# A change to a kernel

A Trainium2 kernel in raw Bass. Each change is traced through the code before it is run; then its result is given, and at the end why.

## The inputs

From the reference program:

~~~python
D_MODEL = 1024
BATCH = 1
SEQ = 512
DEPTH = 2
DEC_BATCH = 8
DEC_SEQ = 8
PAST_LEN = 256
PAGE_SIZE = 128
N_A = DEPTH // 2
N_B = DEPTH - N_A
CONV_W = 31
N_HEADS = 16
N_KV = 4
GROUP = N_HEADS // N_KV
HEAD_DIM = D_MODEL // N_HEADS
KV_W = N_KV * HEAD_DIM
Q_W = N_HEADS * HEAD_DIM
L_CMP = 32
STRIDE = 16
CMP_R = L_CMP // STRIDE
CMP_HID = 2 * HEAD_DIM
L_SEL = 64
TOP_N = 16
WINDOW = 512
Q_BLK = 128
D_FF = (8 * D_MODEL + 3 * 256 - 1) // (3 * 256) * 256
N_MOD = 6 * DEPTH + 4
EPS = 1e-6
FORCE = 1e3
NEG = -1e30
kernel_name = 'yoco_conformer_nsa_decoder_step'
~~~

The reference program's inputs, by name, type and shape:

~~~text
x_prompt: float32 [1, 512, 1024]
x_sample: float32 [8, 8, 1024]
cache_kv: float32 [20, 128, 4, 4, 64]
page_table: int32 [8, 2]
state_win: float32 [8, 256, 2, 4, 64]
state_conv: float32 [1, 8, 30, 1024]
c_prompt: float32 [1, 1024]
c_sample: float32 [8, 1024]
w_ada: float32 [1024, 16384]
b_ada: float32 [16384]
norm_g: float32 [2, 2, 1024]
conv_w_pw1: float32 [1, 1024, 2048]
conv_b_pw1: float32 [1, 2048]
conv_w_dw: float32 [1, 31, 1024]
conv_b_dw: float32 [1, 1024]
conv_ln_g: float32 [1, 1024]
conv_ln_b: float32 [1, 1024]
conv_w_pw2: float32 [1, 1024, 1024]
ffn_w_up: float32 [2, 1024, 5632]
ffn_w_down: float32 [2, 2816, 1024]
kv_norm_g: float32 [1024]
w_kv: float32 [1024, 1536]
w_cmp1: float32 [2, 32, 64, 128]
w_cmp2: float32 [2, 128, 64]
pe_cmp: float32 [2, 32, 64]
nsa_w_in: float32 [1, 1024, 1072]
nsa_w_o: float32 [1, 1024, 1024]
final_norm_g: float32 [1024]
~~~

## The kernel

This version passes the check below. Parts that the changes do not touch are left out, as marked.

~~~python
from contextlib import ExitStack
import concourse.bass as bass
from concourse import mybir
F32 = mybir.dt.float32
F32R = mybir.dt.float32r
I32 = mybir.dt.int32
ACT = mybir.ActivationFunctionType
ALU = mybir.AluOpType
AX = mybir.AxisListType
P = 128
D = 1024
DC = D // P
TP = 512
NB, NT = 8, 8
TS = NB * NT
T = TP + TS
HT = T // 2
CW = 31
# ... lines 19 to 21 left out
NH, NKV, G, HD = 16, 4, 4, 64
LC, ST = 32, 16
NCP = (TP - LC) // ST + 1
PAST = 256
NCS = (PAST + NT - LC) // ST + 1
PG = 128
NPG = PAST // PG
EPS = 1e-6
SCALE = HD ** -0.5
NKS = PAST + TS
FAR = 1e32
SLOPES = [2.0 ** (-8.0 * (h + 1) / NH) for h in range(NH)]
R_NG, R_B1, R_BDW, R_LNG, R_LNB, R_KVG, R_FING, R_PE, R_END = 0, 32, 48, 56, 64, 72, 80, 88, 120
NORMS = [(R_NG, 0, 1), (R_NG + 8, 3, 4), (R_KVG, 12, 13), (R_NG + 16, 6, 7), (R_NG + 24, 9, 10), (R_FING, 14, 15)]
STAT_OF = [0, 1, 2, 2, 3, 4]
GATES = [2, 5, 5, 8, 11, 11]
UNITS = []
for _j in range(DC):
    UNITS += [("pw1", 0, DC, _j * P, P), ("pw1", 0, DC, D + _j * P, P)]
# ... lines 41 to 46 stand in the diff
        for p in range(FHC):
            out += [(f"up{layer}", 0, DC, hf * FH + p * P, P), (f"up{layer}", 0, DC, FF + hf * FH + p * P, P)]
        out += [(f"down{layer}", hf * FH, FHC, m * P, P) for m in range(DC)]
    return out
# ... lines 51 to 55 left out
UNITS += [("in", 0, DC, _m * P, P) for _m in range(DC)] + [("in", 0, DC, D, 3 * NH)]
# ... lines 57 to 62 left out
STEPS = (CW + 3) // 4
RING = 3
LOOP_PAIRS = 3
LOOPS = FHC // LOOP_PAIRS
assert 2 * LOOP_PAIRS % RING == 0
STRIP = 512
N_STRIP = 16 * D // STRIP
# ... lines 70 to 77 stand in the diff
SMP_FRONT = [2, 6, 7, 9, 10, 11, 12, 13]
SMP_BACK = [3, 8, 8, 10, 12, 12, 14, 15]
def KVI(n):
    return PROMPTS[n]
# ... lines 82 to 140 left out
def build(nc, a, o, c):
    ctx = ExitStack()
    with ctx:
        sems = {}
        def S(name):
            if name not in sems:
                sems[name] = ctx.enter_context(nc.semaphore(name))
            return sems[name]
        base = [(nc.sbuf_base + 31) // 32 * 32]
        def at(name, shape, off, dt=F32):
            return nc.alloc_sbuf_tensor_at(name, shape, dt, offset=off)
        def place(name, shape, dt=F32):
# ... lines 153 to 166 left out
        sqb = at("sqb", [P, DC, T], rH)
# ... lines 168 to 173 left out
        u_s = at("u_s", [P, DC, CW - 1 + NT, NB], rF + DC * (CW - 1 + TP) * 4)
        y = at("y", [P, DC, T], rF + (DC * (CW - 1 + TP) + DC * NB * (CW - 1 + NT)) * 4)
        assert DC * (CW - 1 + TP) + DC * NB * (CW - 1 + NT) + DC * T <= 2 * FHC * T
        us4 = at("us4", [P, 4, (CW - 1 + NT) * NB], rF + (DC * (CW - 1 + TP) + DC * NB * (CW - 1 + NT) + DC * T) * 4)
        assert (DC * (CW - 1 + TP) + DC * NB * (CW - 1 + NT) + DC * T + 4 * NB * (CW - 1 + NT)) <= 2 * FHC * T
        rows0 = at("rows0", [P, 5, P], rF + DC * (CW - 1 + TP) * 4 + DC * NB * (CW - 1 + NT) * 4)
# ... lines 180 to 217 left out
        assert o3 + 1312 <= rA + RING_ADA * 4 * STRIP * 4
# ... lines 219 to 230 left out
        r = at("r", [P, T], rR2)
        oTs = at("oTs", [P, DC, TS], rR2)
        rMu = region(T * 4)
        mu = at("mu", [P, T], rMu)
# ... lines 235 to 240 stand in the diff
        stage = at("stage", [P, 2, D], rG)
        P2 = at("P2", [P, 8, 2 * NKV, TP // 16], rG)
        vc_s = at("vc_s", [NCS, NB, NKV, HD], rG)
        taps4 = at("taps4", [P, 2, 4, STEPS, 32], rG)
        ident = place("ident", [P, P])
        ones = place("ones", [P, P])
        vT = place("vT", [P, R_END])
        wdT = place("wdT", [P, CW * DC])
# ... lines 249 to 252 left out
        sel = place("sel", [P, 1 + NB])
        sel32 = place("sel32", [P, 32])
        wd4 = place("wd4", [P, 4, STEPS, DC])
        peb = place("peb", [P, 2])
        acoef = place("acoef", [P, DC, 1 + NB])
        epst = place("epst", [P, 1])
# ... lines 259 to 261 left out
        tmask = place("tmask", [P, NT])
# ... lines 263 to 270 left out
        assert base[0] <= nc.sbuf_usable_end, (base[0], nc.sbuf_usable_end)
        ps = ctx.enter_context(nc.psum_tensor("ps", [P, 8, 512], F32))
        def tile(u, w=P):
            s = 2 * (u % RING)
            return ps[0:w, s:s + 2, 0:HT]
# ... lines 276 to 282 stand in the diff
        stats0 = ps[:, 4:6, 0:HT]
        raw_in = [S(f"raw_in{i}") for i in range(RING)]
        hi_ready, lo_ready = S("hi_ready"), S("lo_ready")
        tile_done, tile_free = S("tile_done"), S("tile_free")
        ada_in = [S(f"ada_in{i}") for i in range(3)]
        ada_used, ada_row, ada_tr, ada_ev = S("ada_used"), S("ada_row"), S("ada_tr"), S("ada_ev")
# ... lines 289 to 294 left out
        def load_unit(sp, u, shift=0):
            name, r0, K, c0, w = UNITS[u]
            slot = u % RING
            src = W[name][r0:r0 + K * P, :].rearrange("(c p) n -> p c n", p=P)
            sp.dma_start(raw[:, slot, 0:K, 0:w], src[:, :, bass.ds(c0 + shift, w)]).then_inc(raw_in[slot], 16)
        def load_ada(sp, n):
            if n >= RING_ADA:
                sp.wait_ge(ada_used, n - RING_ADA + 1)
            c0, k0 = n // 2 * STRIP, n % 2 * 4
            sp.dma_start(ada[:, n % RING_ADA], wada[:, k0:k0 + 4, c0:c0 + STRIP]).then_inc(ada_in[n % RING_ADA], 16)
        SPLIT_AHEAD = 3
# ... lines 306 to 310 left out
        win_rows = a["state_win"].rearrange("b (q e) t h d -> b q e (t h d)", e=2)
# ... lines 312 to 314 left out
        wss = o["win_sample"].rearrange("b s t h d -> b s (t h d)")
        CMP_PLAN = {0: [], 1: [], 2: [("bias", 0), ("turn", 0), ("turn", 1)], 3: [("turn", 2), ("turn", 3)],
# ... lines 317 to 324 left out
                mine = [b for b in range(NB) if TURN[("s_oturn", b, 0)] % 2 == par]
                if mine:
                    turned(eng, ("s_oturn", mine[-1], 0))
        block = ctx.enter_context(nc.Block())
# ... lines 329 to 357 stand in the diff
                load_ada(sp, n_ada)
                n_ada += 1
            u_next = RING
            for u in range(U_PW2):
                sp.wait_ge(lo_ready, u_next - RING + 1)
                load_unit(sp, u_next)
                u_next += 1
                for _k in range(2 * STRIP_PLAN[u]):
# ... lines 366 to 371 stand in the diff
                    sp.wait_ge(lo_ready, u_next - RING + 1)
                    load_unit(sp, u_next)
                    u_next += 1
            for layer in range(2):
                if layer:
                    plain(U_WO)
                    for b in range(NB):
                        if b < 2:
                            sp.wait_ge(tile_done, U_WO)
                        elif b == 2:
                            sp.wait_ge(S("gs_dve"), 2)
                            sp.wait_ge(S("pt_pe"), TURN[("p_gates", 0, 0)] + 1)
                        else:
                            sp.wait_ge(S("s_pv"), b - 2)
                        for pg in range(NPG):
                            page = sp.value_load(pgt[0:1, b * NPG + pg:b * NPG + pg + 1], min_val=0,
                                                 max_val=a["cache_kv"].shape[0] - 1)
                            n = PG // 2
                            sp.dma_start(Cs[b % 3][pg * n:(pg + 1) * n],
                                         page_rows[bass.ds(page, 1), :, :, 512:1024].rearrange("n q e f -> (n q) e f"))\
                                .then_inc(S(f"s_in{b % 3}"), 16)
                        sp.dma_start(Cw[b % 3][:], win_rows[b]).then_inc(S(f"s_in{b % 3}"), 16)
                    sp.wait_ge(S("s_pv"), NB)
                    plain(U_WO + RING)
                for hf in range(2):
# ... lines 397 to 399 left out
                    with sp.Fori(0, LOOPS) as i:
                        for k in range(n):
                            sp.wait_ge(lo_ready, i * n + (u0 + k - RING + 1))
# ... lines 403 to 407 left out
        def _(pool):
            def load_rows(bk):
                if bk >= 5:
                    pool.wait_ge(S("xi_pe"), bk - 4)
# ... lines 412 to 415 left out
                else:
                    src = a["state_conv"].rearrange("l b t d -> (l b t) d")[120 * (bk - 5):120 * (bk - 4), :]
                pool.dma_start(rows_in(bk), src).then_inc(S(f"xi_in{ROW_BUF[bk]}"), 16)
            for bk in range(5):
                load_rows(bk)
            nc.gpsimd.memset(ones[:], 1.0).then_inc(S("const"), 1)
            nc.gpsimd.memset(epst[:], EPS).then_inc(S("const"), 1)
            nc.gpsimd.memset(cpad[:], 0.0).then_inc(S("const"), 1)
            nc.gpsimd.memset(u_p[:, :, 0:CW - 1], 0.0).then_inc(S("const"), 1)
            for bk in range(5, 7):
                load_rows(bk)
            pool.dma_start(pgt[:], a["page_table"].rearrange("b n -> (b n)").unsqueeze(0)).then_inc(S("pg_in"), 16)
            nc.gpsimd.memset(wd4[:], 0.0).then_inc(S("wd4"), 1)
            pool.wait_ge(S("xi_pe"), 7)
            pool.wait_ge(S("wd4"), 1)
            nc.gpsimd.memset(us4[96:P, :, (CW - 4 + NT) * NB:], 0.0).then_inc(S("wd4"), 1)
            pool.wait_ge(S("wd4"), 2)
            pool.wait_ge(S("vec_dve"), 4 + 16)
            for j in range(DC):
                if j >= 2:
# ... lines 436 to 453 stand in the diff
            pool.dma_start(distc[:], c["distc"]).then_inc(S("cb_in"), 16)
            pool.dma_start(maskc[:], c["maskc"]).then_inc(S("cb_in"), 16)
            pool.dma_start(tmask[:], c["tmask"]).then_inc(S("cb_in"), 16)
            pool.dma_start(tabc[:], c["tabc"]).then_inc(S("cb_in"), 16)
# ... lines 458 to 478 left out
            pool.wait_ge(S("st_ck"), sums_done(2))
            pool.dma_start(dist[:], c["dist"]).then_inc(S("dist_in"), 16)
            pool.wait_ge(S("hp_pe"), 3)
            pool.wait_ge(tile_free, U_KV + 10)
            for par in range(2):
                pool.dma_start(Ksw[64 * par:64 * par + 64], kvT[64 - 64 * par:128 - 64 * par, 0:4, 0:TP]).then_inc(S("ksw_in"), 16)
            for tb in range(5):
# ... lines 486 to 490 left out
                else:
                    pool.dma_start(kvs, stage[0:TS, 0, :]).then_inc(S("kv_out0"), 16)
                    pool.wait_ge(S("rt_ev"), 5 * tb + 5)
                    for b in range(NB):
                        pool.dma_start(wss[b, PAST:PAST + NT, :], winst[NT * b:NT * b + NT, 0, :]).then_inc(S("win_out"), 16)
# ... lines 496 to 522 left out
            pool.wait_ge(S("thru"), 32)
        @block.scalar
        def _(act):
            A = nc.scalar.activation
            def split_hi(u, ub=None):
# ... lines 528 to 537 left out
                    act.wait_ge(tile_done, i * n + (u - RING + 1))
                A(wh[:, u % RING, 0:K, 0:w], raw[:, u % RING, 0:K, 0:w], ACT.Copy).then_inc(hi_ready, 1)
            def strip_out(s_, turned):
                if s_ is not None:
# ... lines 542 to 548 stand in the diff
                        q = 4 * turned + k
                        A(mods[:, q, :], ps[:, 7, 16 * k:16 * k + 9], ACT.Identity, bias=badaT[:, q:q + 1]).then_inc(ada_ev, 1)
            def root(st):
                act.wait_ge(S("st_tb"), st)
                A(scrap[:], epst[:], ACT.Sqrt).then_inc(S("st_tb"), 1)
                act.wait_ge(S("st_ck"), sums_done(st))
                A(halves(r[:]), stats if st else stats0, ACT.Sqrt, scale=1.0 / D, bias=epst[:]).then_inc(S("st_rms"), 1)
            def square(st, m):
                act.wait_ge(x_upd, DC * {1: 0, 2: 2, 3: 3, 4: 5}[st] + m + 1)
                if m >= 2:
                    act.wait_ge(S("st_add"), 6 * (st - 1) + max(m - 2, 1))
                A(t2[:, m % 2, :], x[:, m, :], ACT.Square).then_inc(S("st_sq"), 1)
            def norm_hi(k):
                sh = NORMS[k][1]
                if k == 3:
                    act.wait_ge(tile_done, U_IN)
                if k < 5:
                    act.wait_ge(S("n_s"), 3 * k + 3)
                    A(Hh[:, :, TP:T], fs[:], ACT.Copy).then_inc(S("n_hi"), 1)
                for cc in range(DC):
                    act.wait_ge(S("n_t"), DC * k + cc + 1)
# ... lines 570 to 575 stand in the diff
            act.wait_ge(S("const"), 4)
            A(cpad[:, :, 0:1 + NB], ps[:, 6, 0:72].rearrange("p (b k) -> p k b", k=DC), ACT.Copy).then_inc(S("vec_act"), 1)
            def block_out(bk):
                act.wait_ge(S("xi_pe"), bk + 1)
                n = xi_rows[bk]
                src = ps[:, 2 * ROW_BANK[bk] + 1, 0:4 * n].rearrange("p (c t) -> p c t", c=4)
                if bk < 5:
                    dst = x[:, 4:8, bk * P:bk * P + n]
                else:
                    dst = u_s[:, 4:8, 0:CW - 1, 4 * (bk - 5):4 * (bk - 4)].rearrange("p c t b -> p c b t")
                    src = src.rearrange("p c (b t) -> p c b t", b=4)
                A(dst, src, ACT.Copy).then_inc(S("xi_act"), 1)
            def square0(c0, c1):
                for cc in range(c0, c1):
# ... lines 590 to 612 stand in the diff
                  ACT.Identity, bias=vT[:, R_BDW + j:R_BDW + j + 1]).then_inc(S("cs_ev"), 1)
            s_ = STRIPS_FIRST + 1
            for j in range(DC):
                for k in range(2):
                    u = 2 * j + k
                    if u == 1 or STRIP_PLAN[u] > 1:
                        strip_out(s_, s_ - 1)
                        s_ += 1
                    if k == 1:
                        act.wait_ge(tile_done, u + 1)
                        if j >= 2:
                            act.wait_ge(tile_free, 2 * (j - 1))
                        else:
                            act.wait_ge(S("n_lo"), 9)
                        A(halves(t2[:, j % 2, :]), tile(u), ACT.Sigmoid,
                          bias=vT[:, R_B1 + DC + j:R_B1 + DC + j + 1]).then_inc(S("sig"), 1)
                    split_hi(u + SPLIT_AHEAD)
                    if STRIP_PLAN[u]:
                        strip_out(s_, s_ - 1)
# ... lines 632 to 640 stand in the diff
            act.wait_ge(S("cr_ev"), 2)
# ... lines 642 to 660 stand in the diff
            def ffn(layer):
                act.wait_ge(S("n_lo"), 9 * (2 if layer == 0 else 5))
                for hf in range(2):
                    u0 = U_FFN[layer] + hf * F_UNITS
                    q0 = (2 * layer + hf) * FHC
                    for p in range(FHC):
# ... lines 667 to 669 left out
                        split_hi(ua + SPLIT_AHEAD)
                        if q >= 2:
                            act.wait_ge(S("ff_lo"), q - 1)
                        A(halves(t), tile(ua), ACT.Silu).then_inc(S("ff_silu"), 1)
                        split_hi(ua + 1 + SPLIT_AHEAD)
                        act.wait_ge(tile_free, ua + 2)
                        A(ah[:, p, :], t, ACT.Copy).then_inc(S("ff_hi"), 1)
                    for m in range(DC):
                        split_hi(u0 + 2 * FHC + m + SPLIT_AHEAD)
# ... lines 679 to 685 left out
            def cmp_turn(b):
# ... lines 687 to 689 left out
                A(CPv[:, :, b % 4].rearrange("p f h n -> p h n f"),
                  ps[:, 7, :].rearrange("p (h n f) -> p h n f", h=NKV, f=8), ACT.Copy).then_inc(S("cp_act"), 1)
            def cmp_hidden(g2):
                n = 4 * NKV * NCS
                for t in range(2):
# ... lines 695 to 698 left out
                    A(dst, ps[:, 6 + t, 0:n], ACT.Silu, bias=peb[:, t:t + 1]).then_inc(S("hc"), 1)
            def cmp_bias():
                act.wait_ge(S("hp_pe"), 1)
                A(peb[:], ps[:, 6, 0:2], ACT.Copy).then_inc(S("hc"), 1)
                act.wait_ge(S("hc"), 1)
            def cmp_prompt():
                for t in range(2):
                    act.wait_ge(S("hp_pe"), 2 + t)
                    A(t2[:, 0, P * t:P * t + G * NCP], ps[:, 6 + t, 0:G * NCP], ACT.Silu, bias=peb[:, t:t + 1]).then_inc(S("hc"), 1)
# ... lines 708 to 720 left out
            def rows_out(k):
# ... lines 722 to 727 left out
                if g3 == 0 and tb == 0:
                    act.wait_ge(S("cr_out"), 16 * (1 + NT))
                dst = stage[0:n, tb % 2, 512 * g3:512 * g3 + 512] if g3 < 2 else winst[0:n, tb % 2, :]
                A(dst, src, ACT.Copy).then_inc(S("rt_ev"), 1)
                if g3:
                    A(vrow[0:n, tb, g3 - 1].rearrange("p h d -> p (h d)"), src[:, 256:512], ACT.Copy).then_inc(S("rt_ev"), 1)
# ... lines 734 to 754 left out
            def evacuate(m):
# ... lines 756 to 759 left out
                if what == "turn":
                    if freed(m):
                        act.wait_ge(S("pv"), freed(m))
                    K = NCP if x_ == 0 else P
# ... lines 764 to 823 left out
            for tb in range(5):
# ... lines 825 to 828 left out
                A(stage[0:n, tb % 2, 512:1024], ps[0:n, 2 * (tb % 3) + 1, :], ACT.Copy).then_inc(S("fe_act"), 1)
        @block.vector
        def _(dve):
            V = nc.vector
            def split_lo(u):
                if u >= NU:
                    return
                K, w = UNITS[u][2], UNITS[u][4]
                dve.wait_ge(hi_ready, u + 1)
                V.tensor_tensor(wl[:, u % RING, 0:K, 0:w], raw[:, u % RING, 0:K, 0:w],
                                wh[:, u % RING, 0:K, 0:w].bitcast(F32), ALU.subtract).then_inc(lo_ready, 1)
            def norm(k):
                g0, sh, sc = NORMS[k]
# ... lines 842 to 846 left out
                dve.wait_ge(ada_ev, 2 * max(4 * (sh + 1), 4 * (sc + 1)))
                V.scalar_tensor_tensor(acoef[:], mods[:, sc * DC:(sc + 1) * DC, :], 1.0,
                                       vT[:, g0:g0 + DC].unsqueeze(2).to_broadcast([P, DC, 1 + NB]),
                                       ALU.add, ALU.mult).then_inc(S("n_a"), 1)
# ... lines 851 to 865 left out
                V.tensor_tensor(f4, f4, per_seq(mods[:, sh * DC:(sh + 1) * DC, 1:]), ALU.add).then_inc(S("n_s"), 1)
# ... lines 867 to 871 left out
                def low(cc):
                    dve.wait_ge(S("n_hi"), 9 * k + cc + 2)
                    V.scalar_tensor_tensor(Hl[:, cc, 0:TP], t2[:, cc % 2, 0:TP], mods[:, sh * DC + cc, 0:1],
                                           Hh[:, cc, 0:TP].bitcast(F32), ALU.add, ALU.subtract).then_inc(S("n_lo"), 1)
# ... lines 876 to 885 left out
            def add_square(st, m):
                if m in (0, DC - 1):
                    return
                dve.wait_ge(S("st_sq"), DC * st + m + 1)
                if m > 1:
                    dve.wait_ge(S("st_add"), 6 * (st - 1) + m - 1)
                V.tensor_tensor(mu[:], t2[:, 0, :] if m == 1 else mu[:], t2[:, m % 2, :], ALU.add).then_inc(S("st_add"), 1)
            def residual(rs, m, u):
# ... lines 894 to 897 left out
                V.tensor_tensor(rtmp[:, m % 2, :].rearrange("p (b t) -> p b t", b=NB),
                                t[:, 1, HT - TS:HT].rearrange("p (b t) -> p b t", b=NB),
                                mods[:, g, 1:].unsqueeze(2).to_broadcast([P, NB, NT]), ALU.mult).then_inc(S("r_s"), 1)
                V.scalar_tensor_tensor(x[:, m, 0:HT], t[:, 0, :], mods[:, g, 0:1], x[:, m, 0:HT],
                                       ALU.mult, ALU.add).then_inc(S("r_p"), 1)
                V.scalar_tensor_tensor(x[:, m, HT:TP], t[:, 1, 0:TP - HT], mods[:, g, 0:1], x[:, m, HT:TP],
                                       ALU.mult, ALU.add).then_inc(tile_free, 1)
                dve.wait_ge(S("r_s"), DC * rs + m + 1)
# ... lines 906 to 918 stand in the diff
                    for g in range(4):
# ... lines 920 to 925 stand in the diff
                if bk < 5:
                    dst = x[:, 0:4, bk * P:bk * P + n]
                else:
                    dst = u_s[:, 0:4, 0:CW - 1, 4 * (bk - 5):4 * (bk - 4)].rearrange("p c t b -> p c b t")
# ... lines 930 to 935 left out
            dve.wait_ge(S("const"), 4)
            taps = S("conv")
            odd_sum = r[:, 0:TP]
            for j in range(DC):
                ua = 2 * j
                split_lo(ua + SPLIT_AHEAD)
# ... lines 942 to 944 left out
                V.scalar_tensor_tensor(u_p[:, j, n0:n0 + HT], ta[:, 0, :], b1, sg[:, 0:HT], ALU.add, ALU.mult).then_inc(S("glu_p"), 1)
                V.scalar_tensor_tensor(u_p[:, j, n0 + HT:n0 + TP], ta[:, 1, 0:TP - HT], b1, sg[:, HT:TP],
                                       ALU.add, ALU.mult).then_inc(S("glu_p"), 1)
                V.scalar_tensor_tensor(u_s[:, j, n0:, :].rearrange("p t b -> p b t"), ta[:, 1, TP - HT:HT].rearrange("p (b t) -> p b t", b=NB), b1,
                                       sg[:, TP:T].rearrange("p (b t) -> p b t", b=NB), ALU.add, ALU.mult).then_inc(tile_free, 2)
# ... lines 950 to 953 left out
                V.tensor_scalar(acc[0], u_p[:, j, 0:TP], wj[0], vT[:, R_BDW + j:R_BDW + j + 1],
                                ALU.mult, ALU.add).then_inc(taps, 1)
# ... lines 956 to 961 left out
                V.scalar_tensor_tensor(acc[0], u_p[:, j, 2:2 + TP], wj[2], acc[0], ALU.mult, ALU.add).then_inc(taps, 1)
                per = 4
                with dve.Fori(0, (CW - 3) // per) as i:
                    for k in range(3, 3 + per):
                        dve.wait_ge(taps, i * per + (n0 + k - 1))
                        V.scalar_tensor_tensor(acc[k % 2], u_p[:, j, bass.ds(i * per + k, TP)],
                                               wdT[:, bass.ds(i * (per * DC) + (k * DC + j), 1)], acc[k % 2],
                                               ALU.mult, ALU.add).then_inc(taps, 1)
                dve.wait_ge(taps, n0 + CW)
                V.tensor_tensor(acc[0], acc[0], acc[1], ALU.add).then_inc(taps, 1)
            dve.wait_ge(S("ln_mu"), 1)
            dve.wait_ge(S("cs_ev"), DC)
            dve.wait_ge(taps, (CW + 1) * DC)
            for cc in range(DC):
                V.tensor_tensor(y[:, cc, :], y[:, cc, :], mu[:], ALU.subtract).then_inc(S("ln_yc"), 1)
            dve.wait_ge(S("ln_rms"), 1)
# ... lines 978 to 985 left out
            ln_t(1)
            for cc in range(DC):
                if cc + 2 < DC:
# ... lines 989 to 994 stand in the diff
                add_square(1, m)
            def ffn(layer):
                for hf in range(2):
                    u0 = U_FFN[layer] + hf * F_UNITS
                    q0 = (2 * layer + hf) * FHC
                    for p in range(FHC):
                        q = q0 + p
                        split_lo(u0 + 2 * p + SPLIT_AHEAD)
                        dve.wait_ge(tile_done, u0 + 2 * p + 2)
                        dve.wait_ge(S("ff_silu"), q + 1)
                        t = halves(t2[:, q % 2, :])
                        V.tensor_tensor(t, tile(u0 + 2 * p + 1), t, ALU.mult).then_inc(tile_free, 2)
                        split_lo(u0 + 2 * p + 1 + SPLIT_AHEAD)
# ... lines 1008 to 1033 left out
            def cmp_pairs():
                dve.wait_ge(S("cr_out"), 16 * (1 + NT))
# ... lines 1036 to 1047 left out
            for f in range(12):
                u = U_KV + f
                dve.wait_ge(tile_done, u + 1)
                V.tensor_copy(halves(kvT[:, KV_SLOT[f], :]), tile(u)).then_inc(tile_free, 1)
                split_lo(u + SPLIT_AHEAD)
                if f == 9:
                    dve.wait_ge(tile_free, U_KV + 4)
# ... lines 1055 to 1063 left out
            dve.wait_ge(tile_free, U_IN)
            norm(3)
            for t in range(DC):
# ... lines 1067 to 1069 left out
                for par in range(2):
                    V.tensor_scalar(qs[64 * (kv % 2):64 * (kv % 2) + 64, kv // 2, :, 2 * (t % 2) + par, :],
                                    smp_cols(tile(u)[64 * par:64 * par + 64]), -SCALE, None,
                                    ALU.mult).then_inc(S("q_dve") if par == 0 else tile_free, 1)
# ... lines 1074 to 1080 left out
            def scores(n, a):
# ... lines 1082 to 1088 left out
                for par in range(2):
                    g = 2 * (a // 2) + par
                    s = 2 * g + a % 2
                    V.tensor_tensor_reduce(out=Pp[:, n % 2, s, 0:L], in0=ps[:, 2 * (k % 2) + par, 0:L], in1=dist[:, TP - L:TP],
                                           scale=SLOPES[G * kv + g], scalar=3.0e38, op0=ALU.add, op1=ALU.min,
# ... lines 1094 to 1125 left out
            def s_scores(b):
                k = SLOT[("s_score", b, 0)]
                bank, nm = 2 * (k % 2), nminS[:, b % 2, :]
# ... lines 1129 to 1134 left out
                V.tensor_tensor_reduce(out=Ps[:, b % 2, 0, :], in0=ps[:, bank, 0:NKS], in1=tabs[:, b, :],
                                       scale=1.0, scalar=3.0e38, op0=ALU.add, op1=ALU.min,
                                       accum_out=nm[:, 1:2]).then_inc(S("s_z"), 1)
                V.tensor_tensor(z, ps[:, bank, NKS:NKS + NCS], tabc[:], ALU.add).then_inc(S("s_z"), 1)
                V.tensor_tensor_reduce(out=Ps[:, b % 2, 1, :], in0=ps[:, bank + 1, 0:NKS], in1=tabs[:, b, :],
                                       scale=1.0, scalar=3.0e38, op0=ALU.add, op1=ALU.min,
# ... lines 1141 to 1153 left out
            def evacuate(m):
# ... lines 1155 to 1158 left out
                if what == "turn":
                    if freed(m):
                        dve.wait_ge(S("pv"), freed(m))
                    K = NCP if x_ == 0 else P
# ... lines 1163 to 1238 left out
        def _(pe):
            M = nc.tensor.matmul
            def tr(out, in_):
                return nc.tensor.transpose(out, in_, ident[0:in_.shape[0], 0:in_.shape[0]])
            def dense(u, hi, lo, ready=None, tiles=1, midway=None):
                K, w = UNITS[u][2], UNITS[u][4]
                pe.wait_ge(lo_ready, u + tiles)
                if u + tiles > RING:
                    pe.wait_ge(tile_free, u + tiles - RING)
# ... lines 1248 to 1260 left out
            def strip(s_):
                for hf in range(2):
                    n = 2 * s_ + hf
                    pe.wait_ge(ada_in[n % RING_ADA], 16 * (n // RING_ADA + 1))
                    if hf == 0 and s_:
                        pe.wait_ge(ada_row, s_)
                    for g in range(4):
                        last = M(ps[32 * g:32 * g + 32, 6, :], cpad[:, 4 * hf + g, :], ada[:, n % RING_ADA, g, :],
                                 start=(hf == 0), stop=(hf == 1))
                    last.then_inc(ada_used, 1)
            convs = 0
            def turn_strip(s_):
                pe.wait_ge(ada_row, s_ + 1)
                if convs:
                    pe.wait_ge(S("cs_ev"), convs)
# ... lines 1276 to 1282 stand in the diff
                    last = M(ps[:, bank + h, 0:HT], ones[:], src[:, h * HT:(h + 1) * HT], start=(cc == 0), stop=(cc == n - 1))
                last.then_inc(done, 1)
            def stat(st):
                pe.wait_ge(S("st_add"), 6 * st)
                sum_chunk(mu, 0, S("st_ck"), 2)
                pe.wait_ge(S("st_sq"), DC * (st + 1))
                sum_chunk(t2[:, (DC - 1) % 2, :], 1, S("st_ck"), 2)
# ... lines 1290 to 1295 left out
            tr(ps[:, 6, 0:72], rows0[0:72, 4, :]).then_inc(S("c_pe"), 1)
            def block_in(bk):
                n = xi_rows[bk]
                pe.wait_ge(S(f"xi_in{ROW_BUF[bk]}"), 16 * (1 + bk // 5))
                if ROW_BANK[bk] in ROW_BANK[:bk]:
                    before = max(k for k in range(bk) if ROW_BANK[k] == ROW_BANK[bk])
                    pe.wait_ge(S("xi_dve"), before + 1)
                    pe.wait_ge(S("xi_act"), before + 1)
                for cc in range(DC):
# ... lines 1305 to 1338 stand in the diff
            pe.wait_ge(S("xi_act"), 7)
            s_ = STRIPS_FIRST + 1
            def next_strip():
                nonlocal s_
                strip(s_)
                turn_strip(s_ - 1)
# ... lines 1345 to 1351 stand in the diff
                                 us4[:, g, 4 * i * NB:(4 * i + NT) * NB], start=(i == 0), stop=(i == STEPS - 1))
                last.then_inc(S("cs_pe"), 1)
            dense(0, Hh, Hl, normed(0), tiles=RING, midway=next_strip)
            for u in range(U_PW2):
                if u >= RING:
                    dense(u, Hh, Hl, midway=next_strip if STRIP_PLAN[u] > 1 else None)
                if STRIP_PLAN[u]:
                    next_strip()
                if u in CONV_AT:
# ... lines 1361 to 1372 stand in the diff
            for cc in range(DC):
# ... lines 1374 to 1387 stand in the diff
            def updated(u0, K, hi, lo, st, ready, tiles):
                dense(u0, hi, lo, ready, tiles=tiles)
                for m in range(DC):
                    if m >= tiles:
                        dense(u0 + m, hi, lo)
                if st is not None:
                    stat(st)
            updated(U_PW2, DC, Hh, Hl, 1, ln_ready, RING)
# ... lines 1396 to 1439 left out
            def cmp_keys(g2):
                n = 4 * NKV * NCS
                pe.wait_ge(S("hc"), 2 + 2 * g2)
                M(ps[0:HD, 6, 0:n], w2t[:, 0, :], t2[:, 1, 0:n], start=True, stop=True).then_inc(S("kc_pe"), 1)
# ... lines 1444 to 1453 left out
            def cmp_prompt_out():
                pe.wait_ge(S("hc"), 7)
                M(ps[0:HD, 6, 0:G * NCP], w2t[:, 0, :], t2[:, 0, 0:G * NCP], start=True, stop=True).then_inc(S("kc_pe"), 1)
# ... lines 1457 to 1520 left out
            def turn(m):
# ... lines 1522 to 1527 left out
                bank = free_turn(m)
                K = P if br < 2 else NCP
# ... lines 1530 to 1533 left out
            def product(n, x_):
# ... lines 1535 to 1542 left out
                K = P if br < 2 else NCP
# ... lines 1544 to 1548 left out
            def s_keys(m):
                _w, b, br = m
                bank = free_turn(m)
# ... lines 1552 to 1558 left out
            def s_scores(b):
                k = SLOT[("s_score", b, 0)]
                bank = 2 * (k % 2)
# ... lines 1562 to 1580 left out
            def s_turn(m):
# ... lines 1582 to 1585 left out
                bank = free_turn(m)
                for kb in range(3):
                    K = P if kb < 2 else TS
# ... lines 1589 to 1612 left out
            def s_out_turn(m):
                b = m[1]
                pe.wait_ge(S("o_free"), ORD[("sample", b)] + 1)
                bank = free_turn(m)
# ... lines 1617 to 1621 left out
            for m in ATT:
# ... lines 1623 to 1641 left out
                elif what == "s_gates":
                    bank = free_turn(m)
# ... lines 1644 to 1648 left out
                elif what == "p_gates":
                    bank = free_turn(m)
# ... lines 1651 to 1653 left out
                elif what == "vc":
                    bank = free_turn(m)
# ... lines 1656 to 1687 left out
def shape_constants():
# ... lines 1689 to 1710 left out
    sel = np.zeros((P, 1 + NB))
# ... lines 1712 to 1729 left out
    for name, shape in _OUTS:
# ... lines 1731 to 1734 left out
~~~

## The check

Each version is built for the chip and then run in the instruction-level simulator with its race detector on. The run must end, and the outputs must be finite and agree with the reference within bounds. A version can fail by a data race, a semaphore race, a deadlock, NaN or inf, wrong values, a read of memory that it has not written, or a refusal by the build. The simulator fills memory that was never written with NaN and refuses most reads of bytes that still belong to an earlier tile.

## Change 1, to the kernel above

~~~diff
--- before.py
+++ after.py
@@ -41,6 +41,7 @@
 U_PW2 = len(UNITS)
 UNITS += [("pw2", 0, DC, _m * P, P) for _m in range(DC)]
 CONV_AT = {2 * j + 5: j for j in range(DC - 2)}
+ROWS_AT = {2 * j + 3: j for j in range(DC - 1)}
 def _ffn_units(layer):
     out = []
     for hf in range(2):
@@ -70,8 +71,10 @@
 STRIPS_FIRST = 4
 ROW_BUF = [0, 1, 2, 3, 4, 0, 1]
 ROW_BANK = [0, 1, 2, 0, 1, 0, 1]
-STRIP_PLAN = [0, 0, 1] + [2] * 12 + [1]
-assert len(STRIP_PLAN) == U_PW2 and sum(STRIP_PLAN) + 2 == N_STRIP - STRIPS_FIRST
+STRIP_PLAN = [0, 0, 1] + [1, 1, 2, 1] * 3 + [1]
+STRIPS_TAIL, STRIPS_LN = 6, 3
+assert len(STRIP_PLAN) == U_PW2
+assert STRIPS_FIRST + 2 + sum(STRIP_PLAN) + STRIPS_TAIL + STRIPS_LN == N_STRIP
 RING_ADA = 3
 PROMPTS = [(0, 1), (0, 3), (1, 3), (1, 1), (2, 1), (0, 2), (2, 3), (0, 0),
            (3, 3), (1, 0), (1, 2), (2, 0), (2, 2), (3, 1), (3, 2), (3, 0)]
@@ -235,6 +238,7 @@
         dist = at("dist", [P, TP], rMu)
         adarow = at("adarow", [P, STRIP], rMu)
         rS = region(DC * TS * 4)
+        ada_rows = (adarow, at("adarow2", [P, STRIP], rS))
         fs = at("fs", [P, DC, TS], rS)
         qs = at("qs", [P, 2, NB, G, NT], rS)
         rG = region(2 * D * 4)
@@ -276,7 +280,9 @@
         def halves(ap):
             return ap.rearrange("p (b t) -> p b t", b=2)
         def sums_done(st):
-            return DC + 2 * st
+            return 1 + 2 * st
+        def row_of(s_):
+            return ada_rows[s_ >= STRIPS_FIRST + 2]
         def smp_cols(t_):
             return t_[:, 1, HT - TS:HT].rearrange("p (b t) -> p b t", b=NB)
         stats = ps[:, 6:8, 0:HT]
@@ -329,29 +335,11 @@
         @block.sync
         def _(sp):
             sp.dma_start(ident[:], c["ident"]).then_inc(S("id_in"), 16)
-            sp.dma_start(rows0[0:8, 4, :], a["c_prompt"].rearrange("b (k p) -> (b k) p", p=P)).then_inc(S("c_in"), 16)
-            sp.dma_start(rows0[8:72, 4, :], a["c_sample"].rearrange("b (k p) -> (b k) p", p=P)).then_inc(S("c_in"), 16)
             sp.dma_start(sel[:], c["sel"]).then_inc(S("id_in"), 16)
             n_ada = 0
             while n_ada < RING_ADA:
                 load_ada(sp, n_ada)
                 n_ada += 1
-            vrows = rows0[0:R_END, 0, :]
-            at_row = 0
-            for name, n in (("norm_g", 32), ("conv_b_pw1", 16), ("conv_b_dw", 8), ("conv_ln_g", 8),
-                            ("conv_ln_b", 8), ("kv_norm_g", 8), ("final_norm_g", 8), ("pe_cmp", 32)):
-                flat = a[name]
-                dims = "abcd"[:len(flat.shape)]
-                if len(dims) > 1:
-                    flat = flat.rearrange(f"{' '.join(dims)} -> ({' '.join(dims)})")
-                sp.dma_start(vrows[at_row:at_row + n, :], flat.rearrange("(r p) -> r p", p=P)).then_inc(S("vec_in"), 16)
-                at_row += n
-            wd = a["conv_w_dw"].rearrange("a w (c p) -> (a w c) p", p=P)
-            for i in range(2):
-                sp.dma_start(rows0[0:124, 1 + i, :], wd[124 * i:124 * i + 124, :]).then_inc(S("vec_in"), 16)
-            sp.dma_start(rows0[:, 3, :], a["b_ada"].rearrange("(r p) -> r p", p=P)).then_inc(S("vec_in"), 16)
-            load_ada(sp, n_ada)
-            n_ada += 1
             for u in range(RING):
                 load_unit(sp, u)
             while n_ada < 2 * (STRIPS_FIRST + 2) + RING_ADA:
@@ -366,6 +354,9 @@
                     if n_ada < 2 * N_STRIP:
                         load_ada(sp, n_ada)
                         n_ada += 1
+            while n_ada < 2 * N_STRIP:
+                load_ada(sp, n_ada)
+                n_ada += 1
             def plain(to):
                 nonlocal u_next
                 while u_next < to:
@@ -436,18 +427,11 @@
                     pool.wait_ge(S("cs_pe"), j - 1)
                 nc.gpsimd.tensor_tensor(taps4[:, j % 2], sel32[:].unsqueeze(1).unsqueeze(1).to_broadcast([P, 4, STEPS, 32]),
                                         wd4[:, :, :, j:j + 1].to_broadcast([P, 4, STEPS, 32]), ALU.mult).then_inc(S("taps_in"), 1)
-                pool.wait_ge(tile_free, 2 * (j + 1))
-                if j:
-                    pool.wait_ge(S("cs_pe"), j)
-                for g in range(4):
-                    for sh in range(4):
-                        n = (CW - 1 + NT - sh) * NB
-                        pool.dma_start(us4[32 * sh:32 * sh + 32, g, 0:n],
-                                       u_s[32 * g:32 * g + 32, j, sh:, :].rearrange("p t b -> p (t b)")).then_inc(S("us4_in"), 16)
-            pool.wait_ge(ada_used, 2 * N_STRIP)
-            pool.dma_start(o["conv_sample"][0, :, 0:CW - 1 - NT, :],
-                           a["state_conv"][0, :, NT:CW - 1, :]).then_inc(S("thru"), 16)
-            pool.dma_start(wss[:, 0:PAST, :], a["state_win"].rearrange("b s t h d -> b s (t h d)")).then_inc(S("thru"), 16)
+                if j == 0:
+                    pool.wait_ge(ada_used, 2 * STRIPS_FIRST + 4)
+                    pool.dma_start(o["conv_sample"][0, :, 0:CW - 1 - NT, :],
+                                   a["state_conv"][0, :, NT:CW - 1, :]).then_inc(S("thru"), 16)
+                    pool.dma_start(wss[:, 0:PAST, :], a["state_win"].rearrange("b s t h d -> b s (t h d)")).then_inc(S("thru"), 16)
             pool.wait_ge(tile_done, U_PW2 + 1)
             pool.wait_ge(ada_ev, 16 * DC)
             pool.dma_start(w2t[:], a["w_cmp2"].rearrange("t e d -> e t d")).then_inc(S("cb_in"), 16)
@@ -542,7 +526,7 @@
                     act.wait_ge(ada_used, 2 * s_ + 2)
                     if s_:
                         act.wait_ge(ada_tr, s_)
-                    A(adarow[:], ps[:, 6, :], ACT.Copy).then_inc(ada_row, 1)
+                    A(row_of(s_)[:], ps[:, 6, :], ACT.Copy).then_inc(ada_row, 1)
                 if turned is not None:
                     act.wait_ge(ada_tr, turned + 1)
                     for k in range(4):
@@ -570,6 +554,22 @@
                     dst = Hh if k < 5 else xf
                     A(dst[:, cc, 0:TP], t2[:, cc % 2, 0:TP], ACT.Identity,
                       bias=mods[:, sh * DC + cc, 0:1]).then_inc(S("n_hi"), 1)
+            act.dma_start(rows0[0:8, 4, :], a["c_prompt"].rearrange("b (k p) -> (b k) p", p=P)).then_inc(S("c_in"), 16)
+            act.dma_start(rows0[8:72, 4, :], a["c_sample"].rearrange("b (k p) -> (b k) p", p=P)).then_inc(S("c_in"), 16)
+            vrows = rows0[0:R_END, 0, :]
+            at_row = 0
+            for name, n in (("norm_g", 32), ("conv_b_pw1", 16), ("conv_b_dw", 8), ("conv_ln_g", 8),
+                            ("conv_ln_b", 8), ("kv_norm_g", 8), ("final_norm_g", 8), ("pe_cmp", 32)):
+                flat = a[name]
+                dims = "abcd"[:len(flat.shape)]
+                if len(dims) > 1:
+                    flat = flat.rearrange(f"{' '.join(dims)} -> ({' '.join(dims)})")
+                act.dma_start(vrows[at_row:at_row + n, :], flat.rearrange("(r p) -> r p", p=P)).then_inc(S("vec_in"), 16)
+                at_row += n
+            wd = a["conv_w_dw"].rearrange("a w (c p) -> (a w c) p", p=P)
+            for i in range(2):
+                act.dma_start(rows0[0:124, 1 + i, :], wd[124 * i:124 * i + 124, :]).then_inc(S("vec_in"), 16)
+            act.dma_start(rows0[:, 3, :], a["b_ada"].rearrange("(r p) -> r p", p=P)).then_inc(S("vec_in"), 16)
             act.wait_ge(S("c_in"), 32)
             A(rows0[0:72, 4, :], rows0[0:72, 4, :], ACT.Silu).then_inc(S("c_silu"), 1)
             act.wait_ge(S("c_pe"), 1)
@@ -590,23 +590,33 @@
                     A(sqb[:, cc, :], x[:, cc, :], ACT.Square).then_inc(S("st_sq"), 1)
             for bk in range(5):
                 block_out(bk)
-            strip_out(0, None)
             act.wait_ge(S("xi_dve"), 5)
             act.wait_ge(S("xi_act"), 5)
+            square0(0, DC)
+            strip_out(0, None)
+            block_out(5)
             act.wait_ge(S("vec_dve"), 3)
-            square0(0, 3)
             strip_out(1, 0)
-            square0(3, 8)
             for u in range(SPLIT_AHEAD):
                 split_hi(u)
-            strip_out(2, 1)
-            block_out(5)
             block_out(6)
             root(0)
+            strip_out(2, 1)
             strip_out(3, 2)
             strip_out(None, STRIPS_FIRST - 1)
+            norm_hi(0)
             strip_out(STRIPS_FIRST, None)
-            norm_hi(0)
+            def sample_rows(j):
+                if j == 0:
+                    act.wait_ge(S("wd4"), 2)
+                act.wait_ge(tile_free, 2 * (j + 1))
+                if j:
+                    act.wait_ge(S("cs_pe"), j)
+                for g in range(4):
+                    for sh in range(4):
+                        n = (CW - 1 + NT - sh) * NB
+                        A(us4[32 * sh:32 * sh + 32, g, 0:n], u_s[32 * g:32 * g + 32, j, sh:, :].rearrange("p t b -> p (t b)"),
+                          ACT.Copy).then_inc(S("us4_in"), 1)
             def sample_out(j):
                 act.wait_ge(S("cs_pe"), j + 1)
                 A(y[:, j, TP:T].rearrange("p (b t) -> p t b", b=NB), ps[:, 7, TS:2 * TS].rearrange("p (t b) -> p t b", b=NB),
@@ -632,9 +642,14 @@
                         s_ += 1
                     if u in CONV_AT:
                         sample_out(CONV_AT[u])
-            strip_out(None, N_STRIP - 1)
-            sample_out(DC - 2)
-            sample_out(DC - 1)
+                    if u in ROWS_AT:
+                        sample_rows(ROWS_AT[u])
+            for k in range(STRIPS_TAIL):
+                strip_out(s_, s_ - 1)
+                s_ += 1
+                if k == 1:
+                    sample_out(DC - 2)
+            sample_rows(DC - 1)
             act.wait_ge(S("cr_pe"), 1)
             A(stage[0:CW - 1, 0, :].rearrange("p (b f) -> p b f", b=2), ps[0:CW - 1, 0:2, :], ACT.Copy).then_inc(S("cr_ev"), 1)
             A(stage[0:TS, 1, :].rearrange("p (b f) -> p b f", b=2), ps[0:TS, 2:4, :], ACT.Copy).then_inc(S("cr_ev"), 1)
@@ -642,19 +657,28 @@
             act.dma_start(o["conv_prompt"][0, 0], stage[0:CW - 1, 0, :]).then_inc(S("cr_out"), 16)
             for t in range(NT):
                 act.dma_start(o["conv_sample"][0, :, CW - 1 - NT + t, :], stage[NB * t:NB * t + NB, 1, :]).then_inc(S("cr_out"), 16)
+            sample_out(DC - 1)
             act.wait_ge(S("ln_pe"), DC)
-            A(halves(mu[:]), stats, ACT.Copy, scale=1.0 / D).then_inc(S("ln_mu"), 1)
+            A(halves(mu[:]), stats0, ACT.Copy, scale=1.0 / D).then_inc(S("ln_mu"), 1)
             for cc in range(DC):
                 act.wait_ge(S("ln_yc"), cc + 1)
                 A(sqb[:, cc, :], y[:, cc, :], ACT.Square).then_inc(S("ln_sq"), 1)
+                if cc == 1:
+                    strip_out(s_, s_ - 1)
+                    s_ += 1
             act.wait_ge(S("ln_pe"), 2 * DC)
-            A(halves(r[:]), stats, ACT.Sqrt, scale=1.0 / D, bias=epst[:]).then_inc(S("ln_rms"), 1)
+            A(halves(r[:]), stats0, ACT.Sqrt, scale=1.0 / D, bias=epst[:]).then_inc(S("ln_rms"), 1)
+            while s_ < N_STRIP:
+                strip_out(s_, s_ - 1)
+                s_ += 1
             for cc in range(DC):
                 act.wait_ge(S("ln_t"), cc + 1)
                 A(y[:, cc, :], t2[:, cc % 2, :], ACT.Silu, scale=vT[:, R_LNG + cc:R_LNG + cc + 1],
                   bias=vT[:, R_LNB + cc:R_LNB + cc + 1]).then_inc(S("ln_s"), 1)
                 act.wait_ge(S("ln_s"), cc + 1)
                 A(Hh[:, cc, :], y[:, cc, :], ACT.Copy).then_inc(S("ln_hi"), 1)
+                if cc == 1:
+                    strip_out(None, N_STRIP - 1)
             for m in range(DC):
                 split_hi(U_PW2 + m + SPLIT_AHEAD)
                 square(1, m)
@@ -906,13 +930,17 @@
                 V.tensor_tensor(x[:, m, TP:T], x[:, m, TP:T], rtmp[:, m % 2, :], ALU.add).then_inc(x_upd, 1)
             for bk in range(7):
                 if bk == 5:
+                    dve.wait_ge(S("st_sq"), 1)
+                    for cc in range(1, DC):
+                        dve.wait_ge(S("st_sq"), cc + 1)
+                        if cc > 1:
+                            dve.wait_ge(S("st_a0"), cc - 1)
+                        V.tensor_tensor(sqb[:, 0, :], sqb[:, 0, :], sqb[:, cc, :], ALU.add).then_inc(S("st_a0"), 1)
                     dve.wait_ge(S("vec_pe"), 1)
                     V.tensor_copy(vT[:], ps[:, 7, 0:R_END]).then_inc(S("vec_dve"), 1)
                     V.tensor_copy(wdT[:], ps[:, 7, R_END:R_END + 248]).then_inc(S("vec_dve"), 1)
                     V.tensor_copy(badaT[:], ps[:, 7, 384:512]).then_inc(S("vec_dve"), 1)
                     V.tensor_reduce(sel32[:], ident[:].rearrange("p (g c) -> p c g", c=32), AX.X, ALU.add).then_inc(S("vec_dve"), 1)
-                    for u in range(SPLIT_AHEAD):
-                        split_lo(u)
                     dve.wait_ge(S("wd4"), 1)
                     dve.wait_ge(S("vec_dve"), 2)
                     wd_k = wdT[:].rearrange("p (k c) -> p k c", c=DC)
@@ -920,6 +948,9 @@
                         for sh in range(4):
                             V.tensor_copy(wd4[32 * sh:32 * sh + 32, g, 0:(CW - sh + 3) // 4, :],
                                           wd_k[32 * g:32 * g + 32, sh:CW:4, :]).then_inc(S("vec_dve"), 1)
+                if bk == 6:
+                    for u in range(SPLIT_AHEAD):
+                        split_lo(u)
                 dve.wait_ge(S("xi_pe"), bk + 1)
                 n = xi_rows[bk]
                 src = ps[:, 2 * ROW_BANK[bk], 0:4 * n].rearrange("p (c t) -> p c t", c=4)
@@ -989,6 +1020,7 @@
                     ln_t(cc + 2)
                 dve.wait_ge(S("ln_hi"), cc + 1)
                 V.tensor_tensor(Hl[:, cc, :], y[:, cc, :], Hh[:, cc, :].bitcast(F32), ALU.subtract).then_inc(S("ln_lo"), 1)
+            dve.wait_ge(ada_ev, 4 * N_STRIP)
             for m in range(DC):
                 residual(0, m, U_PW2 + m)
                 split_lo(U_PW2 + m + SPLIT_AHEAD)
@@ -1276,7 +1308,7 @@
                 if s_:
                     pe.wait_ge(ada_ev, 4 * s_)
                 for k in range(4):
-                    last = M(ps[:, 7, 16 * k:16 * k + 9], adarow[:, P * k:P * k + P], sel[:], start=True, stop=True)
+                    last = M(ps[:, 7, 16 * k:16 * k + 9], row_of(s_)[:, P * k:P * k + P], sel[:], start=True, stop=True)
                 last.then_inc(ada_tr, 1)
             def sum_chunk(src, cc, done, n=DC, bank=6):
                 for h in range(2):
@@ -1305,34 +1337,29 @@
                     last = tr(ps[:, 2 * ROW_BANK[bk] + cc // 4, (cc % 4) * n:(cc % 4 + 1) * n],
                               rows_in(bk)[:, cc * P:(cc + 1) * P])
                 last.then_inc(S("xi_pe"), 1)
-            def sums0(c0, c1):
-                for cc in range(c0, c1):
-                    pe.wait_ge(S("st_sq"), cc + 1)
-                    sum_chunk(sqb[:, cc, :], cc, S("st_ck"), bank=4)
             for bk in range(5):
                 block_in(bk)
-            pe.wait_ge(S("const"), 4)
-            pe.wait_ge(S("vec_act"), 1)
-            strip(0)
             pe.wait_ge(S("vec_in"), 16 * 11)
             tr(ps[:, 7, 0:R_END], rows0[0:R_END, 0, :])
             tr(ps[:, 7, R_END:R_END + 124], rows0[0:124, 1, :])
             tr(ps[:, 7, R_END + 124:R_END + 248], rows0[0:124, 2, :])
             tr(ps[:, 7, 384:512], rows0[:, 3, :]).then_inc(S("vec_pe"), 1)
+            pe.wait_ge(S("const"), 4)
+            pe.wait_ge(S("vec_act"), 1)
+            strip(0)
+            block_in(5)
             pe.wait_ge(S("vec_dve"), 3)
+            strip(1)
+            turn_strip(0)
             pe.wait_ge(S("xi_dve"), 3)
             pe.wait_ge(S("xi_act"), 3)
-            strip(1)
-            turn_strip(0)
-            sums0(0, 3)
-            strip(2)
-            turn_strip(1)
-            sums0(3, 8)
-            block_in(5)
+            pe.wait_ge(S("st_a0"), DC - 1)
+            sum_chunk(sqb[:, 0, :], 0, S("st_ck"), 1, bank=4)
             block_in(6)
-            strip(3)
-            turn_strip(2)
-            turn_strip(3)
+            for s_ in range(2, STRIPS_FIRST):
+                strip(s_)
+                turn_strip(s_ - 1)
+            turn_strip(STRIPS_FIRST - 1)
             strip(STRIPS_FIRST)
             pe.wait_ge(S("st_rms"), 1)
             pe.wait_ge(S("xi_dve"), 7)
@@ -1345,7 +1372,7 @@
                 s_ += 1
             def sample_conv(j):
                 pe.wait_ge(S("taps_in"), j + 1)
-                pe.wait_ge(S("us4_in"), 16 * 16 * (j + 1))
+                pe.wait_ge(S("us4_in"), 16 * (j + 1))
                 for i in range(STEPS):
                     for g in range(4):
                         last = M(ps[32 * g:32 * g + 32, 7, TS:2 * TS], taps4[:, j % 2, g, i, :],
@@ -1361,12 +1388,12 @@
                     pe.wait_ge(ada_ev, 4 * (s_ - 1))
                     sample_conv(CONV_AT[u])
                     convs += 1
-            turn_strip(N_STRIP - 1)
-            pe.wait_ge(ada_ev, 4 * N_STRIP)
-            for j in range(DC - 2, DC):
-                if j == DC - 1:
-                    pe.wait_ge(S("cs_ev"), DC - 1)
-                sample_conv(j)
+            for k in range(STRIPS_TAIL):
+                next_strip()
+                if k == 1:
+                    pe.wait_ge(ada_ev, 4 * (s_ - 1))
+                    sample_conv(DC - 2)
+                    convs += 1
             pe.wait_ge(tile_free, U_PW2)
             for cc in range(DC):
                 tr(ps[0:CW - 1, cc // 4, (cc % 4) * P:(cc % 4 + 1) * P], u_p[:, cc, TP:TP + CW - 1])
@@ -1374,14 +1401,21 @@
                 last = tr(ps[0:TS, 2 + cc // 4, (cc % 4) * P:(cc % 4 + 1) * P],
                           u_s[:, cc, CW - 1:, :].rearrange("p t b -> p (t b)"))
             last.then_inc(S("cr_pe"), 1)
+            pe.wait_ge(ada_ev, 4 * (s_ - 1))
+            sample_conv(DC - 1)
+            convs += 1
             pe.wait_ge(S("cs_ev"), DC)
             for cc in range(DC):
                 pe.wait_ge(S("conv"), (CW + 1) * (cc + 1))
-                sum_chunk(y[:, cc, :], cc, S("ln_pe"))
+                sum_chunk(y[:, cc, :], cc, S("ln_pe"), bank=4)
+            next_strip()
             pe.wait_ge(S("ln_mu"), 1)
             for cc in range(DC):
                 pe.wait_ge(S("ln_sq"), cc + 1)
-                sum_chunk(sqb[:, cc, :], cc, S("ln_pe"))
+                sum_chunk(sqb[:, cc, :], cc, S("ln_pe"), bank=4)
+            while s_ < N_STRIP:
+                next_strip()
+            turn_strip(N_STRIP - 1)
             def ln_ready(cc):
                 pe.wait_ge(S("ln_lo"), cc + 1)
             pe.wait_ge(S("cr_ev"), 2)
~~~

### Trace

1. The diff, hunk by hunk.
- `ROWS_AT` = {3:0, 5:1, …, 15:6}.
- `STRIP_PLAN` is reshaped; `STRIPS_TAIL`=6 and `STRIPS_LN`=3 are new.
- `adarow2` is placed at `rS` (shared with `fs` and `qs`).
- `sums_done` becomes 1+2·st; `row_of` selects the row buffer.
- SP: the constant loads leave; a loop drains the remaining ada loads.
- Pool: the `us4` DMAs leave; the `thru` DMAs move to j=0.
- ACT: constant loads, prologue order, `sample_rows` (ACT copies into `us4`), tail strips, `sample_out(DC-1)` after the conv rows, LN through `stats0`, strips inside LN.
- DVE: squares summed in `sqb[:,0]` under `st_a0`; `split_lo` moves to bk 6; a wait on `ada_ev`.
- PE: one `sum_chunk`, prologue order, `us4_in` count, tail, `sample_conv(DC-1)` after the conv-row transposes, LN sums in bank 4.

2. Strip count. `N_STRIP` = 16·1024/512 = 32. The plan has 3+12+1 = 16 entries and sums to 1+15+1 = 17. 4+2+17+6+3 = 32, so both asserts hold. PE's `s_` starts at 5, is 6 after the `midway` strip, 23 after the units, 29 after the tail, and 30, 31, 32 through LN. ACT's `s_` takes the same path: 5, then u==1 makes 6, then 23, 29, 32. They agree.

3. SP. It issues ada loads 0..14 up front, 34 in the unit loop (49 in all) and 15 after it. Load n waits `ada_used` n-2, three ahead of use. At u=5 loads 21..24 wait 19..22; strip 9 uses halves 18 and 19, strip 10 uses 20 and 21, and 21 waits only for 19. Does the drain starve the pw2 units? The unit loop has already loaded up to unit 18, and the last strips run in LN, before `updated(U_PW2, ...)` needs more than units 16..18. No cycle.

4. Prologue. ACT runs block_out 0..4, squares (after `xi_dve` 5 and `xi_act` 5), `strip_out(0)`, `block_out(5)`. DVE at bk 5 adds `sqb` chunks: trip cc=1 waits `st_sq` 2, cc=2 waits `st_a0` 1, the last waits `st_a0` 6, ending at 7. PE waits `st_a0` `DC - 1` = 7 and sums with start and stop both true (n=1), in banks 4 and 5 after `xi_dve` 3 and `xi_act` 3 free row block 2. `st_ck` reaches 1 = `sums_done(0)`. `Hh` overwrites `sqb` only after `root(0)`, hence after all those reads. DVE's `split_lo` at bk 6 needs `hi_ready` 3, which ACT gives before `block_out(6)`. PE's block_in(5) precedes its `vec_dve` 3 wait, and DVE needs only `vec_pe`, issued earlier. No cycle.

5. Norm 0 before `strip_out(4)`. `norm(0)` waits `ada_ev` 2·max(4,8) = 16, which strips 0..3 supply. PE's strip(5), the midway of dense(0), waits `ada_row` 5, given after `norm_hi(0)`; the visible lines of `norm_hi` wait on DVE and not on PE. This closes.

6. `adarow2` over `fs`. Does strip 6's row overwrite `fs` while norm 0 reads it? `strip_out(6)` waits `ada_used` 14; PE's strip(6) follows dense(0), which consumes the normalised input. Part of `normed` is left out, but ACT also passes `act.wait_ge(S("n_lo"), 9)` at u=1 before it. The buffer is 512·4 = 2048 bytes, equal to `DC * TS * 4`. At the far end, `dve.wait_ge(ada_ev, 4 * N_STRIP)` stands before the residuals and any later `fs` write.

7. `sample_rows`. Sizes: (38-sh)·8 columns, with 32 partitions starting at multiples of 32, SBUF to SBUF on ACT: legal. Columns read by PE reach (28+8)·8 = 288; sh=3 writes 280, and Pool's memset covers 280 onward, ordered by `act.wait_ge(S("wd4"), 2)`. Producer of `u_s`: `tile_free` 2(j+1), itself behind PE's `xi_act` 7 wait. Reuse: `cs_pe` j. The count is 16 increments per j against `16 * (j + 1)`: j=0 gives 16, j=3 gives 64, j=7 gives 128.

8. Loop order. ACT rows(0) at u=3 serves conv(0) at u=5; at u=15 ACT does sample_out(5), then rows(6) after `cs_pe` 6. PE conv(6) at tail k=1 needs 112, met. Bank 7: before each conv `ada_ev` 4(s_-1) covers all turned strips; `turn_strip` waits `cs_ev` convs. At tail k=2 that is 7, so conv(7) finds the bank read out.

9. The last conv moved after `last.then_inc(S("cr_pe"), 1)`. What does it still read? Matmuls of conv(7) read `taps4[:, j % 2, g, i, :]` with j%2 = 1. Addresses: `stage = at("stage", [P, 2, D], rG)` and `taps4 = at("taps4", [P, 2, 4, STEPS, 32], rG)`. STEPS = 34//4 = 8. One half of `taps4` is 4·8·32·4 = 4096 bytes; one row of `stage` is 1024·4 = 4096 bytes. So `taps4[:, 1]` and `stage[:, 1, :]` are the same bytes, 4096..8191 of `rG`.

10. Who writes `stage[:, 1]`, and when? ACT: `act.wait_ge(S("cr_pe"), 1)`, then a copy to `stage[0:CW - 1, 0, :]`, then a copy to `stage[0:TS, 1, :]`. Partitions 0..63 of the second half are replaced by conv-state rows. On the old order `cr_pe` came after sample_conv(7), so it covered the `taps4` reads. Now PE issues the transposes, raises `cr_pe`, waits `ada_ev` 112, then runs `sample_conv(DC - 1)`. `cr_pe` says nothing about those matmuls.

11. Does another wait close it? ACT's preceding `sample_rows(7)` waits `tile_free` 16 and `cs_pe` 7: conv(6) is over, which protects half 0 only. ACT's `cs_pe` 8 wait is in `sample_out(DC - 1)`, placed after both copies and the DMAs. In the other direction PE waits `cr_ev` 2 only after LN. `us4_in` 128 is raised before ACT's copies, so it lets PE start while ACT writes. Nothing orders them. The architecture page of the Trainium skill says engines run in parallel and unsynchronised access to the same memory is a real hazard.

12. Pool's write of the same half for j=7 needs only `cs_pe` 6 (`j - 1`); its `taps_in` 8 is awaited solely by that late conv. ACT does not wait for it directly either, so that is a second possible unordered pair. If ACT's copy lands first, conv(7) uses wrong taps on partitions 0..63; or the DMA sends taps out as `conv_sample`.

13. Remaining. LN in banks 4 and 5: `tile_free` 16 frees them, and strips in LN use banks 6 and 7; ACT reads `stats0` after `ln_pe`. `mu` at `rMu` is safe because strips from 6 on use `rS`. Pool's early `thru` DMAs touch only DRAM, in rows disjoint from the printed later writes. No further fault.

14. Weighing: counts, strips and semaphore order close. The reuse of `rG` by `stage[0:TS, 1, :]` against `taps4[:, 1]` in conv(7) has no ordering on any schedule, and the race detector should report it before values are compared. A wrong-value result is the lesser possibility. Forecast: a data race in SBUF.

Verdict before the run: it fails with a data race (chance of passing: 4 in 100).

### Result

The version failed with a data race.

~~~text
RaceCondition: Single-core race (core 0)
WRITE(stage_114) without proper synchronization with prior op WRITE(taps4_117) which is Pool instruction #29, but this WRITE is only synchronized with Pool instructions through #28.
Prior Instruction I-1018 :  PL TensorTensor wait:S[cs_pe]>=6 out=[dt.float32@taps4_117_set+1024:[[2048, 128], [1, 1024]]] in=[dt.float32@sel32_126_set:[[32, 128], [0, 4], [0, 8], [1, 32]], dt.float32@wd4_127_set+7:[[256, 128], [8, 32], [0, 32]]] op=AluOpType.mult  update:S[taps_in]++1
Current Instruction I-2158 : ACT Activation out=[dt.float32@stage_114_set+1024:[[2048, 64], [1, 1024]]] in=[dt.float32@ps_set+1024:[[4096, 64], [1, 1024]], 0, 1, 0] func=ActivationFunctionType.Copy  update:S[cr_ev]++1
~~~

## Trying a fix

Step 12 names this pair: `stage_114_set+1024`, row 1 of `stage`, is `taps4_117_set+1024`, half 1 of `taps4`, which Pool's j=7 product writes behind `cs_pe` 6. ACT has seen only `cs_pe` 7. Waiting for `cs_pe` 8 also covers the reads of step 11; row 0 needs nothing more.

~~~diff
--- before.py
+++ after.py
@@ -653,4 +653,5 @@
             act.wait_ge(S("cr_pe"), 1)
             A(stage[0:CW - 1, 0, :].rearrange("p (b f) -> p b f", b=2), ps[0:CW - 1, 0:2, :], ACT.Copy).then_inc(S("cr_ev"), 1)
+            act.wait_ge(S("cs_pe"), DC)
             A(stage[0:TS, 1, :].rearrange("p (b f) -> p b f", b=2), ps[0:TS, 2:4, :], ACT.Copy).then_inc(S("cr_ev"), 1)
             act.wait_ge(S("cr_ev"), 2)
~~~

`cs_pe` reaches 8 after conv(7), which itself waits for `taps_in` 8, so the copy follows both the Pool write and the PE reads. No cycle arises: conv(7) needs `ada_ev` 112 and `us4_in` 128, both raised earlier by ACT, and PE asks for `cr_ev` 2 only after LN. The conv stays behind the row transposes. The remaining risk is a race hidden until now in the moved LN strips or in `adarow2`, or one in left-out lines. Chance of passing: 83 in 100.

The patched version passed the check.

The pass confirms that nothing else in the change fails the check; the patched version was not run on a chip. The added `act.wait_ge(S("cs_pe"), DC)` cures the fault, since conv(7) itself waits for `taps_in` 8. It gives up the overlap of ACT's row 1 copy with conv(7), and keeps that conv behind the row transposes. Calling `sample_out(DC - 1)` before that copy would order it too, through that call's own wait.

## Why change 1 failed

The rule is the message's: two writes of the same bytes by different engines need a wait that orders them. The Trainium skill's architecture page calls unsynchronised concurrent access to one memory a real hazard. Before the change `cr_pe` was raised after conv(7), so ACT's wait for it covered that conv and the Pool product it consumes. ACT's `sample_out(DC - 1)`, with its wait for `cs_pe` 8, also stood before the copies and would have ordered them by itself; the change moved it behind them, so both orderings were lost. A chip can be harmed: the copy can replace taps before conv(7) reads them (not run).

The trace in hindsight. The forecast was right. Steps 9 to 12 decided it. The message names step 12's pair, while step 14 put conv(7)'s reads first; the patched version orders both.

Step 4, "DVE needs only `vec_pe`", is false: before it DVE also waits `st_sq` up to 8, which ACT supplies without PE's `vec_dve` 3 wait, so no cycle follows.

Step 11, "which protects half 0 only", is loose: `cs_pe` 7 also covers conv(5)'s reads of half 1, though not conv(7)'s or Pool's j=7 write.

Step 12, "If ACT's copy lands first, conv(7) uses wrong taps", holds only where the copy lands after Pool's j=7 write and before conv(7)'s reads. Where the copy lands before Pool's write, conv(7) reads the right taps, and the rows in `stage` are the ones that are lost.

Step 5, "wait on DVE and not on PE", holds for `norm_hi(0)` but not for every visible line of `norm_hi`: at `k == 3` it waits for PE's `tile_done`.

Step 6 rested partly on left-out `normed` lines, and step 12's "solely" on printed lines alone. The patched version's pass settles the doubts of steps 3 to 8 and 13 for the simulator.

To carry over. When work is moved past a semaphore increment, or a wait is moved behind a write, list every buffer the old increment or wait covered, aliases at the same offset included, and check each writer that relied on it against the moved work's reads and against the producer that the moved work had waited for.
